# A change to a kernel

A Trainium2 kernel in raw Bass. Each change is traced through the code before it is run; then its result is given, and at the end why.

## The inputs

From the reference program:

~~~python
D_MODEL = 1024
BATCH = 1
SEQ = 512
DEPTH = 1
N_BRANCH = 3
MIX_W = D_MODEL // 2
RWKV_HEAD = 64
RWKV_HEADS = MIX_W // RWKV_HEAD
RWKV_DECAY_RANK = 64
RWKV_A_RANK = 64
RWKV_G_RANK = 128
RWKV_GN_EPS = RWKV_HEAD * 1e-5
S5_GROUP = 16
S5_GROUPS = MIX_W // S5_GROUP
S5_STATE = 64
GLA_HEADS = 4
GLA_DV = MIX_W // GLA_HEADS
GLA_DK = GLA_DV // 2
GLA_GATE_RANK = 16
GLA_GATE_NORM = 16.0
GLA_CHUNK = 64
N_MEM = 256
XA_HEADS = 4
XA_HEAD = D_MODEL // XA_HEADS
D_FF = 2816
CONV_W = 3
NORM_EPS = 1e-6
RWKV_SIZES = (MIX_W, MIX_W, MIX_W, RWKV_DECAY_RANK, RWKV_A_RANK, RWKV_G_RANK)
RWKV_COLS = 3 * MIX_W + RWKV_DECAY_RANK + RWKV_A_RANK + RWKV_G_RANK
S5_COLS = MIX_W
GLA_SIZES = (GLA_HEADS * GLA_DK, GLA_HEADS * GLA_DK, MIX_W, GLA_GATE_RANK, MIX_W)
GLA_COLS = 2 * GLA_HEADS * GLA_DK + 2 * MIX_W + GLA_GATE_RANK
GATE_COLS = N_BRANCH * D_MODEL
IN_SIZES = (RWKV_COLS, S5_COLS, GLA_COLS, GATE_COLS)
N_IN = RWKV_COLS + S5_COLS + GLA_COLS + GATE_COLS
DEPTH_2 = 2
def setup_inputs(seed=0):
    out = dict(first_inputs(seed))
    for name, value in second_inputs(seed + 1).items():
        if name != "x":
            out[name + "_2"] = value
    return out
def setup_inputs(seed=0):
    import zlib
    import numpy as np
    out = dict(_drawn_inputs(seed))
    spreads = {}
    factors = {'rw_w_up': 3.807,
     'rw_a0': 4.933,
     'rw_k_k': 8.0,
     'rw_k_a': 8.0,
     'rw_ln_w': 8.0,
     'rw_ln_b': 8.0,
     's5_a_re': 64.0,
     's5_a_im': 40.856,
     's5_b_re': 58.808,
     's5_b_im': 57.624,
     's5_c_re': 58.96,
     's5_c_im': 57.256,
     's5_log_step': 42.312,
     's5_b_glu': 8.0,
     'gla_norm': 8.0,
     'norm_mem': 8.0,
     'norm_xattn': 8.0,
     'norm_ffn': 3.951,
     'ffn_conv_b': 3.916,
     'ctx_2': 4.053,
     'norm_mix_w_2': 3.673,
     'attn_q_norm_2': 8.0,
     'attn_k_norm_2': 8.0,
     'hgrn_out_norm_2': 6.91,
     'norm_ffn_w_2': 3.218}
    for name, (base, spread) in spreads.items():
        noise = np.random.default_rng([zlib.crc32(name.encode()), seed]).standard_normal(out[name].shape)
        drawn = base * np.exp(spread * noise) if base else spread * noise
        out[name] = __import__('jax').numpy.asarray(drawn.astype(out[name].dtype))
    for name, factor in factors.items():
        out[name] = (out[name] * factor).astype(out[name].dtype)
    return out
~~~

## The kernel

This version passes the check below. Parts that the changes do not touch are left out, as marked.

~~~python
import math
from contextlib import ExitStack, contextmanager
import numpy as np
import concourse.bass as bass
from concourse import mybir
from concourse.alu_op_type import AluOpType as ALU
F32 = mybir.dt.float32
F32R = mybir.dt.float32r
ACT = mybir.ActivationFunctionType
AX = mybir.AxisListType
P = 128
D = 1024
DT = D // P
L = 512
CTX = 256
T = CTX + L
HALF = T // 2
MEM = 256
LAT, CTX_ = slice(CTX, T), slice(0, CTX)
MIX = D // 2
MT = MIX // P
RW_COLS = 3 * MIX + 64 + 64 + 128
FF = 2816
FT = FF // P
NORM_EPS = 1e-6
GN_EPS = 64 * 1e-5
C = 64
# ... lines 28 to 31 left out
ADA_TILES = 2 * 6 * DT
ADA_WIDE = 512
ADA_QUADS = ADA_TILES * P // (4 * ADA_WIDE)
ADA_GROUPS = ADA_QUADS * DT
# ... lines 36 to 60 left out
        self.sem, self.base = sem, 0
    def at(self, k, i=None, per=0):
        return self.base + k if i is None else i * per + (self.base + k)
def counted_turn(k, pe):
    pe.sem_inc(k.count("turns_taken").sem, 1)
class Steps:
    def __init__(self, eng, count):
        self.eng, self.sem, self.n, self.i, self.per = eng, count.sem, count.base, None, 0
    def tick(self):
        self.n += 1
        return 1
    def now(self):
        return self.n if self.i is None else self.i * self.per + self.n
    @contextmanager
    def loop(self, n, per):
        start = self.n
        with self.eng.Fori(0, n) as i:
            self.i, self.per = i, per
            yield i
        assert self.n - start == per, (self.n - start, per)
        self.i, self.n = None, start + n * per
# ... lines 82 to 95 left out
    def sb(self, name, shape, ctx=None, dtype=F32):
        self.made[name] = self.made.get(name, 0) + 1
        if self.made[name] > 1:
            name += f"_{self.made[name]}"
        return (ctx or self.ctx).enter_context(self.nc.sbuf_tensor(name, shape, dtype))
    def count(self, name):
        if name not in self.counts:
            self.counts[name] = Count(self.ctx.enter_context(self.nc.semaphore(name)))
        return self.counts[name]
    def vec(self, name, t=0, w=1):
        return self.V[:, VCOL[name] + t:VCOL[name] + t + w]
    def const(self, name, a=0, w=None):
        w = dict(CONSTS)[name] if w is None else w
        return self.K[:, CCOL[name] + a:CCOL[name] + a + w]
    @contextmanager
    def stage(self):
        ends = {}
# ... lines 113 to 116 left out
    def engine(self, eng, name, ends):
        return Steps(eng, self.count(name))
# ... lines 119 to 128 left out
    k.V = k.sb("vectors", [P, NV])
    k.K = k.sb("constants", [P, NC_])
    k.X = k.sb("residual", [P, DT, T])
    k.ring = k.sb("ring", [P, 2, SLOT])
    k.MOD = k.sb("modulation", [P, ADA_TILES, 2])
    k.BANKS = k.ctx.enter_context(nc.psum_tensor("banks", [P, 8, 512], F32))
# ... lines 135 to 140 left out
        c.base = 8
# ... lines 142 to 144 left out
    k.pool_steps = k.count("gpsimd_steps")
# ... lines 146 to 166 left out
    def at(self, t, cols, rows=slice(0, P)):
        c = slice(cols.start - self.first, cols.stop - self.first)
        return self.hi[rows, t, c], self.lo[rows, t, c]
# ... lines 170 to 185 left out
        before = sum(1 for x in lay.owner[:n % lay.per_slot + 1] if x == name) + (n // lay.per_slot) * len(mine)
# ... lines 187 to 236 left out
def linear(k, section, parts, evac, nslots=None, kt=DT, tiles=4, on="vector", per=1, beside=None, more=None,
# ... lines 238 to 245 left out
    rounded, ready = k.count("weights_rounded"), k.count("weights_split")
# ... lines 247 to 268 left out
        def made(count, place, n=1):
# ... lines 270 to 338 left out
def norm(k, src, n, cols, gain, dst, scale=None, shift=None, ones="ones", scalefree=False):
# ... lines 340 to 408 left out
    e.eng.activation(out, mean, ACT.Ln, scale=scale, bias=eps[0:out.shape[0], :]).then_inc(e.sem, e.tick())
    e.eng.wait_ge(e.sem, e.now())
    e.eng.activation(out, out, ACT.Exp, scale=-0.5).then_inc(e.sem, e.tick())
    e.eng.wait_ge(e.sem, e.now())
def first_block(k, inputs_loaded):
# ... lines 414 to 437 left out
    Y = k.sb("mixer_out", [P, MT, L], s)
# ... lines 439 to 476 left out
def at(buf, t, a=None, b=None):
    a = 0 if a is None else a
    b = buf.shape[2] if b is None else b
    if isinstance(t, int):
        return buf[:, t, a:b]
    return buf[:, bass.ds(t, 1), a:b].rearrange("p a n -> p (a n)")
# ... lines 483 to 504 left out
def rwkv(k, Y, GKD):
    nc = k.nc
    products, operands = k.count("products_ready"), k.count("operands_ready")
    with ExitStack() as s:
        PR = k.sb("rw_cols", [P, 16, L], s)
        A = k.sb("rw_a", [P, MT, L], s)
        G = k.sb("rw_g", [P, MT, L], s)
        KK = k.sb("rw_kk", [P, MT, L], s)
# ... lines 513 to 530 left out
        with ExitStack() as s1:
            CW = k.sb("silu_c_window", [P, DT, ADA_QUADS, 32], s1)
# ... lines 533 to 535 left out
def ada_load(k, sp, n):
    half, c = (k.place["gates0"] + 1) % 2, (n % 2) * 4 * ADA_WIDE
    sp.dma_start(k.ring[:, half, c:c + 4 * ADA_WIDE], k.dram["ada"][n]).then_inc(k.count(f"ada_loaded_{n % 2}").sem, 16)
def rwkv_gates(k, PR, A, G, KK, LD, GKD, CW):
    squashed, made, taken = k.count("squashed"), k.count("products_ready"), k.count("operands_ready")
    fetched, cleared = k.count("small_weights_loaded"), k.count("window_cleared")
    with ExitStack() as s:
        WS = k.sb("rw_up", [P, 2, MIX], s)
        LOW = k.sb("rw_low", [P, 2, L], s)
        N = k.sb("rw_norms", [P, MT, L], s)
        with k.stage() as (block, ends):
# ... lines 547 to 559 left out
            def _(a):
# ... lines 561 to 580 left out
                for t in range(MT):
                    a.wait_ge(squashed.sem, squashed.at(2 + t))
                    a.activation(N[:, t, :], KK[:, t, :], ACT.Square).then_inc(e.sem, e.tick())
                    a.wait_ge(e.sem, e.now())
                    a.sem_inc(taken.sem, 1)
                for t in range(MT):
                    a.wait_ge(made.sem, made.at(3 * MT + 1 + t))
                    inverse_root(e, N[:, t, :], k.PS[t][:], 1.0, k.eps[1e-12])
# ... lines 589 to 591 left out
            def _(pe):
                pe.wait_ge(fetched.sem, fetched.at(16))
                pe.wait_ge(squashed.sem, squashed.at(1))
                for t in range(MT):
                    if t:
                        pe.wait_ge(taken.sem, taken.at(t))
                    c = slice(t * P, t * P + P)
# ... lines 599 to 601 left out
                for t in range(MT):
                    pe.wait_ge(taken.sem, taken.at(MT + 1 + t))
                    pe.matmul(k.PS[t][:], k.const("pair"), N[:, t, :]).then_inc(made.sem, 1)
            @block.vector
            def _(v):
                e = k.engine(v, "vector_steps", ends)
                for t in range(MT):
                    v.tensor_scalar(KK[:, t, :], PR[:, 4 + t, :], k.vec("k_k", t), None, ALU.mult).then_inc(e.sem, e.tick())
# ... lines 610 to 613 left out
                for t in range(MT):
                    v.wait_ge(taken.sem, taken.at(t + 1))
                    v.tensor_scalar(LD[:, t, :], LD[:, t, :], -math.exp(-0.5), None, ALU.mult).then_inc(e.sem, e.tick())
                    v.wait_ge(e.sem, e.now())
                    v.tensor_tensor_scan(PR[:, 12 + t, :], k.const("reset", 0, L), LD[:, t, :], 0.0,
                                         ALU.mult, ALU.add).then_inc(e.sem, e.tick())
                    v.wait_ge(taken.sem, taken.at(2 * MT + 1 + t))
                    v.tensor_tensor(KK[:, t, :], KK[:, t, :], N[:, t, :], ALU.mult).then_inc(e.sem, e.tick())
                    v.wait_ge(e.sem, e.now())
                    v.tensor_scalar(N[:, t, :], A[:, t, :], -1.0, k.vec("k_a", t), ALU.add, ALU.mult).then_inc(e.sem, e.tick())
                    v.wait_ge(e.sem, e.now())
                    v.scalar_tensor_tensor(PR[:, 4 + t, :], N[:, t, :], 1.0, PR[:, 4 + t, :], ALU.add, ALU.mult).then_inc(e.sem, e.tick())
                    v.wait_ge(e.sem, e.now())
                    v.tensor_tensor(LD[:, t, :], PR[:, 12 + t, :], LD[:, t, :], ALU.subtract).then_inc(e.sem, e.tick())
                    v.wait_ge(e.sem, e.now())
                    v.tensor_tensor(A[:, t, :], KK[:, t, :], A[:, t, :], ALU.mult).then_inc(e.sem, e.tick())
                    v.wait_ge(e.sem, e.now())
                ends["vector_steps"] = e.n - k.dve_steps.base
# ... lines 632 to 665 stand in the diff
                for n in range(2, ADA_GROUPS):
                    sp.wait_ge(ada_used.sem, ada_used.at(n))
                    ada_load(k, sp, n)
                sp.wait_ge(ada_used.sem, ada_used.at(ADA_GROUPS + 1))
# ... lines 670 to 840 stand in the diff
                    turned = banks[0][:, h * P:(h + 1) * P].rearrange("p (j r) -> p j r", j=4)[:, :, 0:2 * ADA_QUADS]
                    turned = turned.rearrange("p j (q a) -> p j q a", a=2)
# ... lines 843 to 850 stand in the diff
    ORDER = [(1, 0), (1, 1), (2, 0)]
    for x in range(MT):
        ORDER += [(1, x + 2)] * (x + 2 < MT) + [(2, x + 1)] * (x + 1 < MT) + [(3, x)]
    SUMS = [x for x in ORDER if x[0] < 3]
    with ExitStack() as s:
        A, B = k.sb("gn_a", [P, 2, 2, L], s), k.sb("gn_b", [P, 2, 2, L], s)
        with k.stage() as (block, ends):
            @block.tensor
            def _(pe):
                for n, (part, t) in enumerate(SUMS):
                    bank, x = 4 * (t % 2), t % 2
                    pe.wait_ge(operands.sem, operands.at(n + 1))
                    if part == 1:
                        pe.matmul(k.PS[bank][:], k.const("pair"), Y[:, t, :])
                        pe.matmul(k.PS[bank + 1][:], k.const("pair"), A[:, x, 0, :]).then_inc(products.sem, 1)
                    else:
                        pe.matmul(k.PS[bank + 2][:], k.const("pair"), B[:, x, 0, :]).then_inc(products.sem, 1)
            @block.vector
            def _(v):
                e = k.engine(v, "vector_steps", ends)
                for part, t in ORDER:
                    bank, x = 4 * (t % 2), t % 2
                    y = Y[:, t, :]
                    if part == 1:
                        v.scalar_tensor_tensor(A[:, x, 0, :], PR[:, t, :], k.vec("r_k", t), PR[:, 4 + t, :],
                                               ALU.mult, ALU.mult).then_inc(e.sem, e.tick())
                        v.wait_ge(e.sem, e.now())
                        v.sem_inc(operands.sem, 1)
                    elif part == 2:
                        v.wait_ge(products.sem, products.at(SUMS.index((1, t)) + 1))
                        v.scalar_tensor_tensor(y, k.PS[bank][:], -1.0 / 64, y, ALU.mult, ALU.add).then_inc(e.sem, e.tick())
                        v.tensor_tensor(A[:, x, 1, :], k.PS[bank + 1][:], PR[:, 8 + t, :], ALU.mult).then_inc(e.sem, e.tick())
                        v.wait_ge(e.sem, e.now())
                        v.tensor_tensor(B[:, x, 0, :], y, y, ALU.mult).then_inc(e.sem, e.tick())
                        v.wait_ge(e.sem, e.now())
                        v.sem_inc(operands.sem, 1)
                    else:
                        v.wait_ge(rooted.sem, rooted.at(t + 1))
                        v.scalar_tensor_tensor(y, y, k.vec("ln_w", t), B[:, x, 1, :], ALU.mult, ALU.mult).then_inc(e.sem, e.tick())
# ... lines 890 to 896 left out
            def _(a):
                e = k.engine(a, "scalar_steps", ends)
                for t in range(MT):
                    a.wait_ge(products.sem, products.at(SUMS.index((2, t)) + 1))
# ... lines 901 to 904 left out
def s5(k, Y):
    with ExitStack() as s:
        U = k.sb("s5_in", [P, MT, L], s)
# ... lines 908 to 913 left out
        S = k.sb("s5_gate", [P, MT, L], s)
# ... lines 915 to 925 left out
def s5_states(k, U, Y, s):
    ST = 16
# ... lines 928 to 940 left out
    Z = k.sb("s5_z", [P, 2, L], s)
    QR, QI = k.sb("s5_re_parts", [P, 2, L], s), k.sb("s5_im_parts", [P, 2, L], s)
    fetched, done, ready = k.count("small_weights_loaded"), k.count("squashed"), k.count("operands_ready")
# ... lines 944 to 1012 left out
        ends.update(small_weights_loaded=48, squashed=2, operands_ready=1)
    angles, tables, driven = k.count("angles_ready"), k.count("tables_ready"), k.count("drive_used")
    forced, turned, summed = k.count("products_ready"), k.count("operands_ready"), k.count("exps_ready")
    gelu, turns = k.count("exps_used"), k.count("turns_ready")
    with k.stage() as (block, ends):
# ... lines 1018 to 1116 left out
        ends.update(turns_ready=ST, angles_ready=ST, tables_ready=ST, drive_used=ST, products_ready=ST, operands_ready=ST,
                    exps_ready=ST, exps_used=MT)
# ... lines 1119 to 1130 left out
def gla_decay(k, GKD, GB):
    fetched, made, out, back = (k.count(x) for x in ("small_weights_loaded", "products_ready", "squashed", "operands_ready"))
    with ExitStack() as s:
        WG = k.sb("gla_up", [P, 2 * P], s)
        A, B = k.sb("gla_x", [P, 2, L], s), k.sb("gla_e", [P, 2, L], s)
# ... lines 1136 to 1175 left out
def gla_chunks(k, PG, GB, OT):
    products, operands, exps, left = (k.count(x) for x in ("products_ready", "operands_ready", "exps_ready", "left_made"))
    n_chunks = L // C
    rounds = n_chunks // 2 - 1
    with ExitStack() as s:
        EB, EI, EL = (k.sb("glc_" + n, [P, 2, 2, C], s) for n in ("eb", "ei", "el"))
        DF, KT, AT = (k.sb("glc_" + n, [P, 2, C], s) for n in ("left", "k_tok", "at"))
        V, EE = k.sb("glc_v", [P, 2, 4, C], s), k.sb("glc_end", [P, 2, 2, 1], s)
        VT, S = k.sb("glc_v_tok", [P, 2, P], s), k.sb("glc_state", [P, 2, P], s)
        def bank(b, n):
            return k.PS[b][:, 0:2 * n].rearrange("p (i n) -> p i n", n=n)
        def tokens(c):
            i, b = c
            return slice(b * C, b * C + C) if i is None else bass.ds(i * (2 * C) + b * C, C)
# ... lines 1190 to 1196 left out
        with k.stage() as (block, ends):
            @block.scalar
            def _(a):
                e = k.engine(a, "scalar_steps", ends)
                def exponentials(c):
                    x, tk = c[1] % 2, tokens(c)
                    a.wait_ge(left.sem, value(left, 1, 1, c))
                    a.activation(EL[:, x], DF[:], ACT.Exp).then_inc(e.sem, e.tick())
                    a.activation(EB[:, x], GB[:, :, tk], ACT.Exp).then_inc(e.sem, e.tick())
                    a.activation(EI[:, x], GB[:, :, tk], ACT.Exp, scale=-1.0).then_inc(e.sem, e.tick())
                    a.activation(EE[:, x], GB[:, :, last_token(c)], ACT.Exp).then_inc(e.sem, e.tick())
                    a.activation(V[:, x], PG[:, 4:8, tk], ACT.Copy).then_inc(e.sem, e.tick())
                    a.wait_ge(e.sem, e.now())
                    a.sem_inc(exps.sem, 1)
# ... lines 1211 to 1243 left out
            def _(v):
                e = k.engine(v, "vector_steps", ends)
                t = v.tensor_tensor
                mask = k.const("le").rearrange("p (a n) -> p a n", a=1).to_broadcast([P, 2, C])
# ... lines 1248 to 1381 left out
    scored, maxed, exped, normed, turned, kept_s, kept_v, made, taken = (k.count(x) for x in (
        "scores_ready", "maximum_ready", "exps_ready", "probs_ready", "probs_turned", "turned_kept_scalar",
        "turned_kept_vector", "products_ready", "products_taken"))
# ... lines 1385 to 1417 left out
                def product(j):
                    job = jobs[j]
                    u = last_of[j]
                    pe.wait_ge(kept_s.sem, kept_s.at(u + 1))
                    pe.wait_ge(kept_v.sem, kept_v.at(u + 1))
                    for o in range(len(job.out)):
                        n = first_out[j] + o
                        if n >= 2:
                            pe.wait_ge(taken.sem, taken.at(n - 1))
                        r = job.out[o]
                        base = r.partition_start
                        ps = k.PS[6 + n % 2][base:base + r.hi.shape[0], 0:job.queries]
                        for c in range(job.keys // P):
                            mm = pe.matmul(ps, job.v[o](c), PT[:, j % 2, c, 0:job.queries], start=(c == 0),
                                           stop=(c == job.keys // P - 1))
                        mm.then_inc(made.sem, 1)
# ... lines 1434 to 1513 left out
                def exponentials(u):
                    job = jobs[units[u][0]]
                    b, x = 2 * (u % 2), slice(u % 2, u % 2 + 1)
                    a.wait_ge(maxed.sem, maxed.at(u + 1))
                    if u >= 2:
                        a.wait_ge(turned.sem, turned.at(u - 1))
                    sc = k.BANKS[:].rearrange("p b n -> p (b n)")[:, b * 512:b * 512 + job.keys]
                    a.activation(PB[:, u % 2, 0:job.keys], sc, ACT.Exp, scale=scale, bias=NM[:, x],
                                 accum_out=SM[:, x]).then_inc(e.sem, e.tick())
                    a.wait_ge(e.sem, e.now())
                    a.sem_inc(exped.sem, 1)
# ... lines 1525 to 1547 left out
        U = Split(k, "ffn_hidden", L, s, first=CTX, tiles=FT)
# ... lines 1549 to 1593 left out
    def normed(dst, layer, which, with_ctx=True):
# ... lines 1595 to 1688 left out
        V = k.sb("gq_values", [P, T // P, 256], s)
# ... lines 1690 to 1692 left out
        both = [H.operand(LAT), H.operand(CTX_)]
# ... lines 1694 to 1713 left out
    groups = [(j, qt) for j, (t, cols, keys) in enumerate(pairs) for qt in range((cols.stop - cols.start) // P)]
# ... lines 1715 to 1720 left out
    scored, maxed, exped, inverted, normed, turned, kept_s, kept_v, multiplied, high_taken, low_taken = (
        k.count(x) for x in ("scores_ready", "maximum_ready", "exps_ready", "sums_inverted", "probs_ready", "probs_turned",
                             "turned_kept_scalar", "turned_kept_vector", "group_multiplied",
                             "output_high_taken", "products_taken"))
# ... lines 1725 to 1869 left out
                def exponentials(u):
                    keys = of(u)[6]
                    b, x = 2 * (u % 2), slice(u % 4, u % 4 + 1)
                    a.wait_ge(maxed.sem, maxed.at(u + 1))
                    if u >= 3:
                        a.wait_ge(turned.sem, turned.at(u - 2))
                    a.activation(PB[:, u % 3, 0:keys], flat[:, b * 512:b * 512 + keys], ACT.Exp, scale=scale, bias=NM[:, x],
                                 accum_out=SM[:, x]).then_inc(e.sem, e.tick())
                    a.wait_ge(e.sem, e.now())
                    a.sem_inc(exped.sem, 1)
# ... lines 1880 to 1914 left out
    squared, summed, rooted, normed, swapped, turned = (k.count(x) for x in (
        "squared", "squares_summed", "rooted", "operands_ready", "products_ready", "products_taken"))
# ... lines 1917 to 2018 left out
def hgrn(k, H, OH):
    C2 = 2 * C
    NCH, NHALF = T // C2, T // C
# ... lines 2022 to 2031 left out
    ACCS = [(GATE, 0), (FORWARD, 0), (FORWARD, 1), (BACKWARD, 0), (BACKWARD, 1), (VALUE, 0), (VALUE, 1), (QUERY, 0)]
    NA, NT = len(ACCS), 5
# ... lines 2034 to 2053 left out
    with ExitStack() as s:
        def sb(name, shape, dtype=F32):
            return k.sb("hg_" + name, shape, s, dtype)
# ... lines 2057 to 2068 left out
        EE, EC = sb("half_ends", [P, 2, NHALF]), sb("chunk_ends", [P, 2, NCH])
        KT, VT = sb("k_tok", [P, 2, 5, P]), sb("v_tok", [P, NCH, P])
        AT = sb("scores", [P, LCH, C2])
# ... lines 2072 to 2076 left out
        done, back = k.count("squashed"), k.count("operands_ready")
# ... lines 2078 to 2214 left out
                def update(h, d):
                    pe.wait_ge(*cleared(use(h, ("v_tok", 0, 1))))
                    pe.wait_ge(*cleared(use(h, ("k_tok", d, 1))))
                    for b, xs in enumerate((range(0, 4), range(4, 5))):
                        ps = fill(h, ("update", d, b))
                        for x in xs:
                            mm = pe.matmul(ps[:, (x % 4) * P:(x % 4) * P + P], KT[:, d, x, :], VT[:, ORDER[d][x], :])
                        filled(mm)
# ... lines 2223 to 2433 left out
                def mask(h, d):
                    v.wait_ge(*full(h, ("scores", d, 0)))
                    ps = bank(h, ("scores", d, 0)).rearrange("p (c n) -> p c n", n=C2)
                    own, other = slice(d * C, d * C + C), slice((1 - d) * C, (1 - d) * C + C)
                    tri = TRI[own, 0:C2].rearrange("p (a n) -> p a n", a=1).to_broadcast([C, LCH, C2])
                    rest = TRI[other, C2:C2 + C].rearrange("p (a n) -> p a n", a=1).to_broadcast([C, LCH, C])
                    t(AT[own], ps[own], tri, ALU.mult).then_inc(e.sem, e.tick())
                    t(A2[other, :, other], ps[other, :, other], rest, ALU.mult).then_inc(e.sem, e.tick())
                    v.wait_ge(e.sem, e.now())
                    v.sem_inc(n["cleared_by_vector"].sem, 1)
                    if d:
                        v.sem_inc(n["scores_masked"].sem, 1)
# ... lines 2446 to 2459 left out
                            v.tensor_scalar(SS[:, d, 0, :], bank(h, ("update", d, 0))[:, 0:P], EC[:, d, c:c + 1], None,
                                            ALU.mult).then_inc(e.sem, e.tick())
# ... lines 2462 to 2468 left out
                def take(h):
                    v.wait_ge(*full(h, ("out", 0, 0)))
                    v.tensor_copy(OH[:, h, :], bank(h, ("out", 0, 0))).then_inc(e.sem, e.tick())
                    v.wait_ge(e.sem, e.now())
                    v.sem_inc(n["cleared_by_vector"].sem, 1)
                    t(SQ[:], OH[:, h, :], OH[:, h, :], ALU.mult).then_inc(n["head_squared"].sem, 1)
# ... lines 2475 to 2531 left out
    inv = np.float32(10000.0) ** (-(np.arange(16, dtype=np.float32) * np.float32(2.0) / np.float32(32)))
# ... lines 2533 to 2573 left out
    def tokens(x):
        return np.ascontiguousarray(x.reshape(-1, DT, P).transpose(2, 1, 0))
# ... lines 2576 to 2632 left out
~~~

## The check

Each version is built for the chip and then run in the instruction-level simulator with its race detector on. The run must end, and the outputs must be finite and agree with the reference within bounds. A version can fail by a data race, a semaphore race, a deadlock, NaN or inf, wrong values, a read of memory that it has not written, or a refusal by the build. The simulator fills memory that was never written with NaN and refuses most reads of bytes that still belong to an earlier tile.

## Change 1, to the kernel above

~~~diff
--- before.py
+++ after.py
@@ -632,34 +632,55 @@
             ends.update(squashed=1 + MT, products_ready=4 * MT, operands_ready=3 * MT, window_cleared=1,
                         small_weights_loaded=16)
 def rwkv_chunks(k, PR, B, KK, LX, Y, CW):
-    products, operands, exps, read = (k.count(x) for x in ("products_ready", "operands_ready", "exps_ready", "exps_used"))
-    NH = 4
+    NH, NCK = 4, L // C
+    PRODUCTS, VECTOR, SCALAR = [], [], []
+    for i in range(NCK + 1):
+        j = i - 1
+        prep, state = i < NCK, j >= 0
+        PRODUCTS += [("pair", i)] * prep + [("r", j)] * state + [("n2", i), ("m2a1", i)] * prep + [("u", j)] * state
+        PRODUCTS += [("n4", i), ("a2", i), ("n8", i)] * prep + [("y", j)] * state + [("tokens", i), ("inv16", i)] * prep
+        PRODUCTS += [("z", j)] * state + [("f32", i), ("inv32", i), ("f64", i), ("inv64", i)] * prep
+        VECTOR += [("n", i), ("n2", i), ("far", i), ("m2a1", i), ("n4", i), ("a2", i), ("n8", i)] * prep + [("z", j)] * state
+        VECTOR += [("inv16", i), ("f32", i), ("inv32", i)] * prep + [("scaled", i + 1)] * (i + 1 < NCK) + [("f64", i), ("inv64", i)] * prep
+        SCALAR += [("r", j), ("u", j), ("y", j)] * state + [("tokens", i)] * prep + [("exps", i + 1)] * (i + 1 < NCK)
+        SCALAR += [("invt32", i), ("invt64", i)] * prep
+    VECTOR.insert(0, ("scaled", 0))
+    SCALAR.insert(0, ("exps", 0))
+    PRODUCTS.append(("turned", 0))
+    products, operands, moved = (k.count(x) for x in ("products_ready", "operands_ready", "moved_by_scalar"))
+    def product(key, i):
+        return products.sem, products.at(PRODUCTS.index((key, i)) + 1)
+    def vector(key, i):
+        return operands.sem, operands.at(VECTOR.index((key, i)) + 1)
+    def scalar(key, i):
+        return moved.sem, moved.at(SCALAR.index((key, i)) + 1)
     with ExitStack() as s:
-        def buf(name):
-            return k.sb("rwc_" + name, [P, NH, C], s)
-        EL, EX, EN, BI, V = (buf(x) for x in ("el", "ex", "en", "bi", "v"))
-        BT, KT, VT = (buf(x) for x in ("b_tok", "k_tok", "v_tok"))
-        N, NT, F32T, F64T, M2T, A1T, A2T = (buf(x) for x in ("n", "nt", "f32t", "f64t", "m2t", "a1t", "a2t"))
-        INV, Z = buf("inv"), buf("z")
-        N2, N2T, INVT, FW, R, U = EN, BI, V, N, NT, EN
-        EE = k.sb("rwc_end", [P, NH, 1], s)
+        def buf(name, n=1):
+            return [k.sb("rwc_" + name, [P, NH, C], s) for _ in range(n)]
+        EL, EX, BT, KT, VT, M2T, A1T, A2T, INV = (buf(x, 2) for x in (
+            "el", "ex", "b_tok", "k_tok", "v_tok", "m2t", "a1t", "a2t", "inv"))
+        EE = [k.sb("rwc_end", [P, NH, 1], s) for _ in range(2)]
+        N, NT, F32T, F64T, N2, N2T, INVT, R, Z = (buf(x)[0] for x in (
+            "n", "nt", "f32t", "f64t", "n2", "n2t", "invt", "r_then_u", "z"))
+        U = R
+        ENBI = k.sb("rwc_en_bi", [P, 2, NH, C], s)
+        EN, BI = ENBI[:, 0], ENBI[:, 1]
+        FW = N
         banks = k.PS
-        PER_P = 13
-        PER_A = ADA_QUADS
         ada_used, ada_moved = k.count("ada_used"), k.count("ada_moved")
         ada_loaded = [k.count(f"ada_loaded_{x}") for x in range(2)]
         ada_half = (k.place["gates0"] + 1) % 2
         ADA = banks[7]
-        CWC = k.sb("silu_c_chunk", [P, ADA_QUADS, 32], s)
         NONE = k.sb("no_rows", [P, P], s)
         nothing = k.count("no_rows_cleared")
-        windowed = k.count("window_moved")
         finite = k.K[:, CCOL["ones"]:CCOL["ones"] + ADA_WIDE]
-        MROWS = k.sb("modulation_rows", [P, ADA_WIDE], s)
+        MROWS = ENBI.rearrange("p a t c -> p (a t c)")
         def mask(name):
             return k.const(name).rearrange("p (a n) -> p a n", a=1).to_broadcast([P, NH, C])
         def half(b, h):
             return banks[b][:, h * NH * C:(h + 1) * NH * C].rearrange("p (i n) -> p i n", n=C)
+        def tokens(i):
+            return slice(i * C, i * C + C)
         with k.stage() as (block, ends):
             @block.sync
             def _(sp):
@@ -670,171 +691,219 @@
                 k.load_slot(sp, k.place["gates0"] + 1)
             @block.gpsimd
             def _(g):
-                e = k.engine(g, "gpsimd_steps", ends)
-                g.memset(NONE[:], 0.0).then_inc(e.sem, e.tick())
-                g.wait_ge(e.sem, e.now())
-                g.sem_inc(nothing.sem, 1)
-                with e.loop(L // C, 1) as i:
-                    g.wait_ge(ada_used.sem, ada_used.at(1, i, PER_A))
-                    g.tensor_copy(CWC[:], CW[:, bass.ds(i, 1), :, :].rearrange("p a q n -> p (a q) n")).then_inc(e.sem, e.tick())
-                    g.wait_ge(e.sem, e.now())
-                    g.sem_inc(windowed.sem, 1)
-                ends["gpsimd_steps"] = e.n - k.pool_steps.base
+                g.memset(NONE[:], 0.0).then_inc(nothing.sem, 1)
             @block.scalar
             def _(a):
                 e = k.engine(a, "scalar_steps", ends)
-                with e.loop(L // C, 4) as i:
-                    a.wait_ge(read.sem, read.at(1, i, 1))
-                    tk = bass.ds(i * C, C)
-                    a.activation(EL[:], PR[:, 12:16, tk], ACT.Exp).then_inc(e.sem, e.tick())
-                    a.activation(EX[:], LX[:, :, tk], ACT.Exp).then_inc(e.sem, e.tick())
-                    a.activation(EE[:], PR[:, 12:16, bass.ds(i * C + (C - 1), 1)], ACT.Exp).then_inc(e.sem, e.tick())
-                    a.activation(EN[:], PR[:, 12:16, tk], ACT.Exp, scale=-1.0).then_inc(e.sem, e.tick())
+                def give():
                     a.wait_ge(e.sem, e.now())
-                    a.sem_inc(exps.sem, 1)
+                    a.sem_inc(moved.sem, 1)
+                def exponentials(i):
+                    tk = tokens(i)
+                    if i:
+                        a.wait_ge(*product("tokens", i - 1))
+                    if i >= 2:
+                        a.wait_ge(*vector("z", i - 2))
+                    a.activation(EN, PR[:, 12:16, tk], ACT.Exp, scale=-1.0).then_inc(e.sem, e.tick())
+                    a.activation(EX[i % 2][:], LX[:, :, tk], ACT.Exp).then_inc(e.sem, e.tick())
+                    a.activation(EL[i % 2][:], PR[:, 12:16, tk], ACT.Exp).then_inc(e.sem, e.tick())
+                    a.activation(EE[i % 2][:], PR[:, 12:16, i * C + C - 1:i * C + C], ACT.Exp).then_inc(e.sem, e.tick())
+                    give()
+                exponentials(0)
+                for i in range(NCK + 1):
+                    j, x = i - 1, i % 2
+                    if j >= 0:
+                        a.wait_ge(*product("r", j))
+                        a.activation(R[:], half(4, 0), ACT.Copy).then_inc(moved.sem, 1)
+                        a.wait_ge(*product("u", j))
+                        a.activation(U[:], half(5, 0), ACT.Copy, scale=-1.0).then_inc(moved.sem, 1)
+                        a.wait_ge(*product("y", j))
+                        a.activation(Y[:, :, tokens(j)], half(6, 0), ACT.Copy).then_inc(moved.sem, 1)
+                    if i < NCK:
+                        a.wait_ge(*product("tokens", i))
+                        a.activation(VT[x][:], half(2, 1), ACT.Copy).then_inc(e.sem, e.tick())
+                        a.activation(KT[x][:], half(2, 0), ACT.Copy).then_inc(e.sem, e.tick())
+                        a.activation(BT[x][:], half(6, 1), ACT.Copy).then_inc(e.sem, e.tick())
+                        give()
+                        if i + 1 < NCK:
+                            exponentials(i + 1)
+                        for f in ("32", "64"):
+                            a.wait_ge(*product("f" + f, i))
+                            a.activation(INVT[:], half(3, 1), ACT.Copy).then_inc(moved.sem, 1)
                 a.wait_ge(ada_used.sem, ada_used.at(ADA_GROUPS + 2))
-                a.activation(MROWS[:], ADA, ACT.Copy).then_inc(e.sem, e.tick())
-                a.wait_ge(e.sem, e.now())
-                a.sem_inc(ada_moved.sem, 1)
+                a.activation(MROWS, ADA, ACT.Copy).then_inc(ada_moved.sem, 1)
                 ends["scalar_steps"] = e.n - k.act_steps.base
             @block.tensor
             def _(pe):
+                n = [0]
+                def modulate(i, q):
+                    m = i * ADA_QUADS + q
+                    pe.wait_ge(ada_loaded[m % 2].sem, ada_loaded[m % 2].at(16 * (m // 2 + 1)))
+                    for j in range(4):
+                        c = ((m % 2) * 4 + j) * ADA_WIDE
+                        mm = pe.matmul(ADA[32 * j:32 * j + 32, :], CW[:, i, q, :],
+                                       k.ring[:, ada_half, c:c + ADA_WIDE], start=False, stop=False)
+                    mm.then_inc(ada_used.sem, 1)
+                def group(dst, terms):
+                    for t in range(NH):
+                        for p in range(2):
+                            r = slice(64 * p, 64 * p + 64)
+                            for x, (lhs, rhs) in enumerate(terms):
+                                rr = k.const("ident")[r, 64 * p:64 * p + 64] if rhs is None else rhs[r, t, :]
+                                mm = pe.matmul(dst[r, t, :], lhs[r, t, :], rr, start=(x == 0), stop=(x == len(terms) - 1))
+                    return mm
+                def done(mm, key, i):
+                    assert PRODUCTS[n[0]] == (key, i)
+                    n[0] += 1
+                    mm.then_inc(products.sem, 1)
                 pe.wait_ge(nothing.sem, nothing.at(1))
                 pe.matmul(ADA, NONE[:], finite, start=True, stop=False).then_inc(ada_used.sem, 1)
-                with pe.Fori(0, L // C) as i:
-                    n = [0]
-                    def modulate(q):
-                        if q == 0:
-                            pe.wait_ge(windowed.sem, windowed.at(1, i, 1))
-                            counted_turn(k, pe)
-                        pe.wait_ge(ada_loaded[q % 2].sem, ada_loaded[q % 2].at(16 * (q // 2 + 1), i, 8 * PER_A))
-                        counted_turn(k, pe)
-                        for j in range(4):
-                            c = ((q % 2) * 4 + j) * ADA_WIDE
-                            mm = pe.matmul(ADA[32 * j:32 * j + 32, :], CWC[:, q, :],
-                                           k.ring[:, ada_half, c:c + ADA_WIDE], start=False, stop=False)
-                        mm.then_inc(ada_used.sem, 1)
-                    def ready():
-                        n[0] += 1
-                        pe.wait_ge(operands.sem, operands.at(n[0], i, PER_P))
-                        counted_turn(k, pe)
-                    def batch(*groups):
-                        for dst, terms in groups:
-                            for t in range(NH):
-                                for p in range(2):
-                                    r = slice(64 * p, 64 * p + 64)
-                                    for x, (lhs, rhs) in enumerate(terms):
-                                        rr = k.const("ident")[r, 64 * p:64 * p + 64] if rhs is None else rhs[r, t, :]
-                                        mm = pe.matmul(dst[r, t, :], lhs[r, t, :], rr, start=(x == 0),
-                                                       stop=(x == len(terms) - 1))
-                        mm.then_inc(products.sem, 1)
-                        if n[0] % 2 == 0:
-                            modulate(n[0] // 2 - 1)
-                    ready()
-                    batch((half(0, 0), [(BI, None)]), (half(0, 1), [(EN, None)]), (half(1, 0), [(V, None)]),
-                          (half(1, 1), [(EX, BI)]), (half(2, 0), [(BI, EX)]), (half(2, 1), [(EN, EX)]),
-                          (half(3, 0), [(BI, EL)]), (half(3, 1), [(EN, EL)]))
-                    ready()
-                    batch((half(4, 0), [(NT, N)]), (half(4, 1), [(N, NT)]))
-                    ready()
-                    batch((half(5, 0), [(N2T, INV)]), (half(5, 1), [(N2T, N2)]), (half(6, 0), [(N2, N2T)]))
-                    ready()
-                    batch((half(4, 0), [(N2T, INV)]), (half(4, 1), [(N2, N2T)]))
-                    ready()
-                    batch((half(5, 0), [(N2T, INV)]))
-                    for _ in range(2):
-                        ready()
-                        batch((half(4, 0), [(F32T if n[0] == 6 else F64T, INV)]), (half(4, 1), [(INV, None)]))
-                        ready()
-                        batch((half(5, 0), [(INVT, FW)]))
-                    ready()
-                    batch((half(4, 0), [(EX, Z), (M2T, VT)]))
-                    ready()
-                    batch((half(5, 0), [(INV, R)]))
-                    ready()
-                    batch((half(6, 0), [(Z, EL), (U, A1T), (VT, A2T)]))
-                    ready()
-                    batch((half(4, 0), [(BT, U), (KT, VT)]))
-                    assert n[0] == PER_P
+                for i in range(NCK + 1):
+                    j, x, y = i - 1, i % 2, (i - 1) % 2
+                    prep, state = i < NCK, j >= 0
+                    if prep:
+                        pe.wait_ge(*vector("scaled", i))
+                        if i:
+                            pe.wait_ge(*vector("a2", i - 1))
+                        group(half(0, 0), [(EX[x], BI)])
+                        done(group(half(0, 1), [(BI, EX[x])]), "pair", i)
+                    if state:
+                        if j:
+                            pe.wait_ge(*vector("z", j - 1))
+                        pe.wait_ge(*vector("inv64", j))
+                        pe.wait_ge(*scalar("tokens", j))
+                        done(group(half(4, 0), [(EX[y], Z), (M2T[y], VT[y])]), "r", j)
+                    if prep:
+                        modulate(i, 0)
+                        pe.wait_ge(*vector("n", i))
+                        group(half(1, 0), [(NT, N)])
+                        done(group(half(1, 1), [(N, NT)]), "n2", i)
+                        group(half(2, 0), [(EN, EX[x])])
+                        done(group(half(2, 1), [(BI, EL[x])]), "m2a1", i)
+                    if state:
+                        pe.wait_ge(*scalar("r", j))
+                        done(group(half(5, 0), [(INV[y], R)]), "u", j)
+                    if prep:
+                        pe.wait_ge(*vector("n2", i))
+                        group(half(3, 0), [(N2T, INV[x])])
+                        group(half(3, 1), [(N2T, N2)])
+                        done(group(half(1, 0), [(N2, N2T)]), "n4", i)
+                        pe.wait_ge(*vector("far", i))
+                        done(group(half(0, 0), [(EN, EL[x])]), "a2", i)
+                        modulate(i, 1)
+                        pe.wait_ge(*vector("n4", i))
+                        group(half(1, 0), [(N2T, INV[x])])
+                        done(group(half(1, 1), [(N2, N2T)]), "n8", i)
+                    if state:
+                        pe.wait_ge(*scalar("u", j))
+                        if j:
+                            pe.wait_ge(*scalar("y", j - 1))
+                        done(group(half(6, 0), [(Z, EL[y]), (U, A1T[y]), (VT[y], A2T[y])]), "y", j)
+                    if prep:
+                        pe.wait_ge(*vector("m2a1", i))
+                        group(half(2, 0), [(EN, None)])
+                        group(half(6, 1), [(BI, None)])
+                        done(group(half(2, 1), [(PR[:, 8:12, tokens(i)], None)]), "tokens", i)
+                        pe.wait_ge(*vector("n8", i))
+                        done(group(half(3, 0), [(N2T, INV[x])]), "inv16", i)
+                    if state:
+                        done(group(half(4, 1), [(BT[y], U), (KT[y], VT[y])]), "z", j)
+                    if prep:
+                        modulate(i, 2)
+                        for f, F in (("32", F32T), ("64", F64T)):
+                            pe.wait_ge(*vector("inv16" if f == "32" else "inv32", i))
+                            group(half(1, 0), [(F, INV[x])])
+                            done(group(half(3, 1), [(INV[x], None)]), "f" + f, i)
+                            modulate(i, 3 if f == "32" else 5)
+                            pe.wait_ge(*vector("f" + f, i))
+                            pe.wait_ge(*scalar("invt" + f, i))
+                            done(group(half(3, 0), [(INVT, FW)]), "inv" + f, i)
+                            if f == "32":
+                                modulate(i, 4)
                 pe.matmul(ADA, NONE[:], finite, start=False, stop=True).then_inc(ada_used.sem, 1)
                 pe.wait_ge(ada_moved.sem, ada_moved.at(1))
                 for h in range(4):
                     mm = pe.transpose(banks[0][:, h * P:(h + 1) * P], MROWS[:, h * P:(h + 1) * P], k.const("ident"))
-                mm.then_inc(products.sem, 1)
+                done(mm, "turned", 0)
             @block.vector
             def _(v):
                 e = k.engine(v, "vector_steps", ends)
+                tt = v.tensor_tensor
+                n = [0]
+                def give(key, i):
+                    assert VECTOR[n[0]] == (key, i)
+                    n[0] += 1
+                    v.wait_ge(e.sem, e.now())
+                    v.sem_inc(operands.sem, 1)
+                def scale(i):
+                    tk, x = tokens(i), i % 2
+                    v.wait_ge(*scalar("exps", i))
+                    tt(BI, B[:, :, tk], EN, ALU.mult).then_inc(e.sem, e.tick())
+                    tt(EX[x][:], KK[:, :, tk], EX[x][:], ALU.mult).then_inc(e.sem, e.tick())
+                    v.wait_ge(e.sem, e.now())
+                    tt(EN, PR[:, 4:8, tk], EN, ALU.mult).then_inc(e.sem, e.tick())
+                    tt(EL[x][:], PR[:, 0:4, tk], EL[x][:], ALU.mult).then_inc(e.sem, e.tick())
+                    give("scaled", i)
                 v.memset(Z[:], 0.0).then_inc(e.sem, e.tick())
-                v.wait_ge(e.sem, e.now())
-                v.sem_inc(read.sem, 1)
-                tt = v.tensor_tensor
-                with e.loop(L // C, 35) as i:
-                    tk = bass.ds(i * C, C)
-                    n = [0]
-                    def give():
+                scale(0)
+                for i in range(NCK + 1):
+                    j, x, y = i - 1, i % 2, (i - 1) % 2
+                    prep, state = i < NCK, j >= 0
+                    if prep:
+                        v.wait_ge(*product("pair", i))
+                        tt(N[:], half(0, 1), mask("lt16"), ALU.mult).then_inc(e.sem, e.tick())
+                        tt(NT[:], half(0, 0), mask("gt16"), ALU.mult).then_inc(e.sem, e.tick())
                         v.wait_ge(e.sem, e.now())
-                        v.sem_inc(operands.sem, 1)
-                    def take():
-                        n[0] += 1
-                        v.wait_ge(products.sem, products.at(n[0], i, PER_P))
-                    v.wait_ge(exps.sem, exps.at(1, i, 1))
-                    tt(BI[:], B[:, :, tk], EN[:], ALU.mult).then_inc(e.sem, e.tick())
-                    v.wait_ge(e.sem, e.now())
-                    tt(EN[:], PR[:, 4:8, tk], EN[:], ALU.mult).then_inc(e.sem, e.tick())
-                    v.wait_ge(e.sem, e.now())
-                    tt(EL[:], PR[:, 0:4, tk], EL[:], ALU.mult).then_inc(e.sem, e.tick())
-                    tt(EX[:], KK[:, :, tk], EX[:], ALU.mult).then_inc(e.sem, e.tick())
-                    v.tensor_copy(V[:], PR[:, 8:12, tk]).then_inc(e.sem, e.tick())
-                    give()
-                    take()
-                    for dst, b, h in ((BT, 0, 0), (KT, 0, 1), (VT, 1, 0)):
-                        v.tensor_copy(dst[:], half(b, h)).then_inc(e.sem, e.tick())
-                    for dst, b, h, m in ((NT, 1, 1, "gt16"), (F32T, 1, 1, "gt32"), (F64T, 1, 1, "gt64"),
-                                         (N, 2, 0, "lt16"), (M2T, 2, 1, "lt"), (A1T, 3, 0, "le"), (A2T, 3, 1, "le")):
-                        tt(dst[:], half(b, h), mask(m), ALU.mult).then_inc(e.sem, e.tick())
-                    v.wait_ge(e.sem, e.now())
-                    tt(INV[:], mask("id64"), N[:], ALU.subtract).then_inc(e.sem, e.tick())
-                    give()
-                    take()
-                    v.tensor_copy(N2[:], half(4, 0)).then_inc(e.sem, e.tick())
-                    v.tensor_copy(N2T[:], half(4, 1)).then_inc(e.sem, e.tick())
-                    give()
-                    take()
-                    tt(INV[:], INV[:], half(5, 0), ALU.add).then_inc(e.sem, e.tick())
-                    v.tensor_copy(N2[:], half(5, 1)).then_inc(e.sem, e.tick())
-                    v.tensor_copy(N2T[:], half(6, 0)).then_inc(e.sem, e.tick())
-                    give()
-                    take()
-                    tt(INV[:], INV[:], half(4, 0), ALU.add).then_inc(e.sem, e.tick())
-                    v.tensor_copy(N2T[:], half(4, 1)).then_inc(e.sem, e.tick())
-                    give()
-                    take()
-                    tt(INV[:], INV[:], half(5, 0), ALU.add).then_inc(e.sem, e.tick())
-                    give()
-                    for _ in range(2):
-                        take()
-                        v.tensor_copy(FW[:], half(4, 0)).then_inc(e.sem, e.tick())
-                        v.tensor_copy(INVT[:], half(4, 1)).then_inc(e.sem, e.tick())
-                        give()
-                        take()
-                        tt(INV[:], INV[:], half(5, 0), ALU.subtract).then_inc(e.sem, e.tick())
-                        give()
-                    take()
-                    v.tensor_copy(R[:], half(4, 0)).then_inc(e.sem, e.tick())
-                    give()
-                    take()
-                    v.tensor_scalar(U[:], half(5, 0), -1.0, None, ALU.mult).then_inc(e.sem, e.tick())
-                    give()
-                    take()
-                    v.tensor_copy(Y[:, :, tk], half(6, 0)).then_inc(e.sem, e.tick())
-                    v.sem_inc(operands.sem, 1)
-                    take()
-                    tt(Z[:], Z[:], half(4, 0), ALU.add).then_inc(e.sem, e.tick())
-                    v.wait_ge(e.sem, e.now())
-                    tt(Z[:], Z[:], EE[:].to_broadcast([P, NH, C]), ALU.mult).then_inc(e.sem, e.tick())
-                    v.wait_ge(e.sem, e.now())
-                    v.sem_inc(read.sem, 1)
-                v.wait_ge(products.sem, products.at(PER_P * (L // C) + 1))
+                        tt(INV[x][:], mask("id64"), N[:], ALU.subtract).then_inc(e.sem, e.tick())
+                        give("n", i)
+                        v.wait_ge(*product("n2", i))
+                        v.tensor_copy(N2T[:], half(1, 1)).then_inc(e.sem, e.tick())
+                        v.tensor_copy(N2[:], half(1, 0)).then_inc(e.sem, e.tick())
+                        give("n2", i)
+                        tt(F32T[:], half(0, 0), mask("gt32"), ALU.mult).then_inc(e.sem, e.tick())
+                        tt(F64T[:], half(0, 0), mask("gt64"), ALU.mult).then_inc(e.sem, e.tick())
+                        give("far", i)
+                        v.wait_ge(*product("m2a1", i))
+                        tt(M2T[x][:], half(2, 0), mask("lt"), ALU.mult).then_inc(e.sem, e.tick())
+                        tt(A1T[x][:], half(2, 1), mask("le"), ALU.mult).then_inc(e.sem, e.tick())
+                        give("m2a1", i)
+                        v.wait_ge(*product("n4", i))
+                        v.tensor_copy(N2T[:], half(1, 0)).then_inc(e.sem, e.tick())
+                        tt(INV[x][:], INV[x][:], half(3, 0), ALU.add).then_inc(e.sem, e.tick())
+                        v.tensor_copy(N2[:], half(3, 1)).then_inc(e.sem, e.tick())
+                        give("n4", i)
+                        v.wait_ge(*product("a2", i))
+                        tt(A2T[x][:], half(0, 0), mask("le"), ALU.mult).then_inc(e.sem, e.tick())
+                        give("a2", i)
+                        v.wait_ge(*product("n8", i))
+                        tt(INV[x][:], INV[x][:], half(1, 0), ALU.add).then_inc(e.sem, e.tick())
+                        v.tensor_copy(N2T[:], half(1, 1)).then_inc(e.sem, e.tick())
+                        give("n8", i)
+                    if state:
+                        v.wait_ge(*product("z", j))
+                        tt(Z[:], Z[:], half(4, 1), ALU.add).then_inc(e.sem, e.tick())
+                        v.wait_ge(e.sem, e.now())
+                        tt(Z[:], Z[:], EE[y][:].to_broadcast([P, NH, C]), ALU.mult).then_inc(e.sem, e.tick())
+                        give("z", j)
+                    if prep:
+                        v.wait_ge(*product("inv16", i))
+                        tt(INV[x][:], INV[x][:], half(3, 0), ALU.add).then_inc(e.sem, e.tick())
+                        give("inv16", i)
+                        v.wait_ge(*product("f32", i))
+                        v.tensor_copy(FW[:], half(1, 0)).then_inc(e.sem, e.tick())
+                        give("f32", i)
+                        v.wait_ge(*product("inv32", i))
+                        tt(INV[x][:], INV[x][:], half(3, 0), ALU.subtract).then_inc(e.sem, e.tick())
+                        give("inv32", i)
+                        if i + 1 < NCK:
+                            scale(i + 1)
+                        v.wait_ge(*product("f64", i))
+                        v.tensor_copy(FW[:], half(1, 0)).then_inc(e.sem, e.tick())
+                        give("f64", i)
+                        v.wait_ge(*product("inv64", i))
+                        tt(INV[x][:], INV[x][:], half(3, 0), ALU.subtract).then_inc(e.sem, e.tick())
+                        give("inv64", i)
+                v.wait_ge(*product("turned", 0))
                 pairs = k.MOD[:].rearrange("p (q j h) a -> p h j q a", j=4, h=4)
                 bias = k.vec("ada_b", 0, ADA_TILES).rearrange("p (q j h a) -> p h j q a", j=4, h=4, a=1)
                 for h in range(4):
@@ -843,8 +912,8 @@
                     tt(pairs[:, h], turned, bias[:, h].to_broadcast([P, 4, ADA_QUADS, 2]), ALU.add).then_inc(e.sem, e.tick())
                 v.wait_ge(e.sem, e.now())
                 ends["vector_steps"] = e.n - k.dve_steps.base
-            ends.update(exps_used=1 + L // C, exps_ready=L // C, operands_ready=PER_P * (L // C),
-                        products_ready=PER_P * (L // C) + 1, ada_used=2 + ADA_GROUPS, ada_moved=1, window_moved=L // C, no_rows_cleared=1,
+            ends.update(products_ready=len(PRODUCTS), operands_ready=len(VECTOR), moved_by_scalar=len(SCALAR),
+                        ada_used=2 + ADA_GROUPS, ada_moved=1, no_rows_cleared=1,
                         ada_loaded_0=8 * ADA_GROUPS, ada_loaded_1=8 * ADA_GROUPS)
 def rwkv_out(k, PR, G, Y):
     operands, products, rooted = k.count("operands_ready"), k.count("products_ready"), k.count("rooted")
~~~

### Trace

1. Hunks in order.
- Hunk 1: event lists `PRODUCTS`, `VECTOR`, `SCALAR`; new count `moved_by_scalar`; `EL, EX, BT, KT, VT, M2T, A1T, A2T, INV, EE` doubled; `U = R`, `FW = N`; `EN, BI` and `MROWS` share `ENBI`; `V`, `CWC`, `windowed` and `exps_*` go.
- Hunk 2: gpsimd keeps only the memset; ScalarE takes the PSUM copies of `R, U, Y, VT, KT, BT, INVT`; TensorE and VectorE are unrolled with chunk i's preparation beside chunk i-1's state; banks 0 to 7.
- Hunk 3: `ends` from the list lengths.

2. List order against code. TensorE calls `done` as pair, r, n2, m2a1, u, n4, a2, n8, y, tokens, inv16, z, f32, inv32, f64, inv64, which matches `PRODUCTS`. VectorE gives scaled0, n, n2, far, m2a1, n4, a2, n8, z, inv16, f32, inv32, scaled, f64, inv64, matching `VECTOR`. ScalarE raises `moved` at exps0, r, u, y, tokens, exps, invt32, invt64, matching `SCALAR`. The asserts hold.

3. Modulation counts. `ADA_TILES` = 96, `ADA_QUADS` = 96·128/2048 = 6, `ADA_GROUPS` = 48. `modulate(i, q)` runs q = 0,1,2,3,4,5 for i = 0..7; m = 6i+q. The old wait was 48i + 16(q//2+1); the new is 16(3i + q//2 + 1), the same. `ada_used` ends at 50 = `ADA_GROUPS + 2`. `CW[:, i, q, :]` is [P,32] with i < DT = 8; the writer of `CW` is left out, in the earlier `rwkv_gates` stage.

4. Is `moved` raised out of order by mixing `then_inc` and `sem_inc`? Each `a.sem_inc` follows `a.wait_ge(e.sem, e.now())` on its own activations, issued after the direct increments. At invt32, the previous increment is the `give()` of exps(i+1), already issued by the sequencer. ScalarE alone raises the count, so each value has one meaning.

5. Deadlock? Trip i=1 on TensorE: scaled1 needs exps1, which needs tokens0, done in trip 0. r0 needs inv64(0) and scalar tokens0, both earlier. VectorE waits for z0 after n8(1); TensorE reaches z0 needing scalar u0, m2a1(1) and n8(1), all given before. ScalarE's exps(i+1) waits on vector z(i-1), whose product precedes f32(i) on TensorE, so invt32 is not blocked. No cycle forms.

6. Bank 0. pair(i) overwrites both halves; it waits `vector("a2", i - 1)`, after the last read `tt(A2T[x][:], half(0, 0), ...)`. a2(i) waits far(i), after the reads for N, NT, F32T, F64T. Closed.

7. Bank 1. n2(i) waits n(i), later than f64(i-1)'s copy. n4 waits n2(i), n8 waits n4(i), f32 waits inv16(i), f64 waits inv32(i). Each covers the previous read.

8. Bank 2. tokens(i) waits m2a1(i). m2a1(i) overwrites what ScalarE read for `VT`, `KT` at tokens(i-1); the r group has just waited `scalar("tokens", j)`. Closed.

9. Bank 3. n4(i) waits n2(i), after inv64(i-1). inv16 waits n8, after n4's reads. f32 writes half(3,1) after inv16(i). inv32 waits scalar invt32 and vector f32; f64 waits inv32; ScalarE's read of (3,1) and VectorE's read of (3,0) are separated by products each time. No overlap.

10. Banks 4 and 5. r(j) waits z(j-1), the last reader of (4,1). z(j) follows the waits scalar r(j) and u(j). u(j) rewrites bank 5 after scalar u(j-1), waited before y(j-1). `U` overwrites `R` only after product u(j), which read `R`. `R` is rewritten after r(j), which follows z(j-1), the last reader of `U`; the Trainium skill's "TensorE: Matmul & The Clock Gate" states matmuls end in program order. The ScalarE writes of `R` and `U` are chained through TensorE's wait on scalar r.

11. Bank 6. Is y(j) safe against the read of (6,1) at tokens(j)? The r(j) group waited scalar tokens(j), so yes. Does the reverse hold? In trip i=1 TensorE runs `done(group(half(6, 0), ...), "y", 0)`, raising products. ScalarE passes `a.wait_ge(*product("y", j))` and runs `a.activation(Y[:, :, tokens(j)], half(6, 0), ACT.Copy)`. TensorE meanwhile has only `pe.wait_ge(*vector("m2a1", i))`, long met, then `group(half(2, 0), ...)` and `group(half(6, 1), [(BI, None)])`. The only wait on scalar y is `scalar("y", j - 1)`, for the previous chunk and only before the y group. So eight matmuls write columns 256..511 of bank 6, on all 128 partitions, while ScalarE reads columns 0..255 of the same bank. The Trainium skill's "PSUM — Partial Sum Buffer" states that a TensorE write and a ScalarE read on one bank and quadrant collide even at disjoint columns, and that guarding must go by bank and quadrant. No semaphore orders the pair in trips 1 to 7. With only eight short matmuls in between, overlap in time is also likely.

12. SBUF rewrites.
- `EN` by exps(i+1): waits tokens(i), after pair, m2a1, a2 read it; vector's scale(i) precedes through pair(i). `BI` in scale(i+1) follows exps(i+1).
- `EX`, `EL`, `EE` of parity (i+1)%2: waits z(i-1), after r, y, z of chunk i-1.
- `VT[x], KT[x], BT[x]` at tokens(i): z(i-2) ran in trip i-1 on TensorE.
- `M2T[x]`, `A1T[x]`, `A2T[x]`, `INV[x]`: read for chunk i-2 in trip i-1, before pair(i).
- `Z`: written after product z(j), after r and y read it; the memset ticks `e.sem`, covered by give scaled0.
- `N` as `FW`: f32(i) follows n2(i) and give n; `N` at n(i+1) follows inv64(i).
- In `scale`, `EN` is overwritten after the inner wait.
All close.

13. `MROWS` over `ENBI`: 2·4·64 = 512 = `ADA_WIDE`. ScalarE writes it after `ada_used` 50, from the closing matmul that follows every TensorE read of `EN`, `BI`. The transposes into bank 0 follow r(7), which waited inv64(7), later than a2(7).

14. Written bits. Two halves of a bank use `start=True` per group, and each group's terms are consecutive, so no open accumulation is cleared; clearing leaves data intact. Bank 7 is touched only by the modulation.

15. Values and space. The pairings match the old code: (0,0) EX·BI feeds NT, F32T, F64T; (0,1) feeds N; BT, KT, VT come from BI, EN, `PR[:, 8:12]`. `PR[:, 8:12, tokens(i)][r, t, :]` is a fp32 SBUF stationary operand of 64 columns. Buffers grow from about 20 KiB to about 29 KiB per partition; the total cannot be formed, since `SLOT`, `NV`, `NC_` are left out.

16. Weighing. The unordered pair in step 11 stands on the printed lines and exists on every schedule from trip 1. Running out of space is possible but unshown. The forecast is a bank conflict on bank 6 between the `Y` copy and the `BI` transpose products, reported as a data race.

Verdict before the run: it fails with a data race (chance of passing: 14 in 100).

### Result

The version failed with a data race.

~~~text
PsumBankConflict: PSUM bank conflict (core 0): Activation READ(banks) and the earlier PE WRITE(banks) both use PSUM bank 6, partitions 0-31, and nothing orders them: the earlier instruction is PE instruction #774 and engine Activation is only synchronized with PE instructions through #761.
Prior Instruction I-1863 :  PE Matmult out=[dt.float32@banks_set+3456:[[4096, 64], [1, 64]]] in=[dt.float32@constants_set:[[1728, 64], [1, 64]], dt.float32@rwc_en_bi_set+384:[[512, 64], [1, 64]]] start_tensor_calc=True stop_tensor_calc=True tile_size=(64, 64) tile_position=(0, 0) 
Current Instruction I-1300 : ACT Activation wait:S[products_ready]>=37 out=[dt.float32@mixer_out_set:[[2048, 128], [512, 4], [1, 64]]] in=[dt.float32@banks_set+3072:[[4096, 128], [1, 256]], 0, 1, 0] func=ActivationFunctionType.Copy  update:S[moved_by_scalar]++1
~~~

## Trying a fix

Step 11 found it. PE #774 writes columns 384..447 of bank 6 from `BI`; the Activation waiting for `products_ready` >= 37 reads columns 0..255 for `Y`. TensorE needs `scalar("y", j)` before `half(6, 1)`; `scalar("y", j - 1)` is a chunk too old.

~~~diff
--- before.py
+++ after.py
@@ -803,4 +803,6 @@
                         pe.wait_ge(*vector("m2a1", i))
                         group(half(2, 0), [(EN, None)])
+                        if state:
+                            pe.wait_ge(*scalar("y", j))
                         group(half(6, 1), [(BI, None)])
                         done(group(half(2, 1), [(PR[:, 8:12, tokens(i)], None)]), "tokens", i)
~~~

The `Y` copy now ends before TensorE starts the `BI` transposes in trips 1 to 7. Product y(j) is raised before the new wait, so ScalarE can always meet it and no cycle forms. No count changes. The other shared banks, recounted for both halves and both readers, have a wait each way. What remains is a second fault that the early stop hid, such as values or a race in left-out lines. Chance of passing: 88 in 100.

The patched version passed the check.

The passing run confirms the fault and shows no second one under this check; the patched version was not run on a chip. The added wait cures the fault and keeps the change. It gives up the overlap of the `Y` copy with the `BI` transposes, and makes `scalar("y", j - 1)` redundant.

## Why change 1 failed

The Trainium skill's "PSUM — Partial Sum Buffer" gives the rule: two engines must be ordered per bank and 32-partition quadrant, even at disjoint columns. It measured `PSUM_COLLISION` and wrong reads when such accesses overlap, so this version could raise that error or give wrong values on a chip too (not run). Before the change the token transposes went to banks 0 and 1, and bank 6 was rewritten only after later `ready()` handoffs.

The trace in hindsight. Step 11 decided it by testing both directions on bank 6. Step 4 says "At invt32, the previous increment is the `give()` of exps(i+1)"; at i=7 no exponentials run, and it is the `give()` of tokens(7), which leaves that step's conclusion intact. Step 12 lists pair among the readers of `EN`; the pair groups read only `EX` and `BI`, and TensorE reads `EN` in m2a1, a2 and tokens, so the wait on tokens(i) still covers every reader. Step 3 rested on the left-out writer of `CW`, and step 15 on the unprinted `SLOT`, `NV` and `NC_`. The build accepted the space, and the patched version, with the same buffers and `CW` reads, settles both doubts for the check. The trace named no second fault, and the run showed none.

To carry over. When a rewrite packs two products into halves of one PSUM bank and drops lock-step handoff between engines, check each half's reader against TensorE's next write to either half, in both directions. Disjoint columns of one bank and quadrant give no protection between two engines.
